# A change to a kernel

A Trainium2 kernel in Tile. Each change is traced through the code before it is run; then its result is given, and at the end why.

## The inputs

From the reference program:

~~~python
D_MODEL = 1024
BATCH = 1
SEQ = 2048
DEPTH = 2
CHUNK = 64
TM_HEAD = 64
TM_WIDTH = D_MODEL // 2
TM_HEADS = TM_WIDTH // TM_HEAD
TM_DECAY_RANK = 64
TM_AICL_RANK = 64
TM_LN_EPS = 64e-5
SC_WIDTH = D_MODEL // 2
SC_KERNEL = 3
CF_WIDTH = D_MODEL // 2
CF_KERNEL = 31
SSD_HEAD = 64
SSD_WIDTH = D_MODEL // 2
SSD_HEADS = SSD_WIDTH // SSD_HEAD
SSD_STATE = 128
SSD_GROUPS = 2
SSD_HPG = SSD_HEADS // SSD_GROUPS
SSD_CONV = 4
SSD_XBC = SSD_WIDTH + 2 * SSD_GROUPS * SSD_STATE
TM_COLS = 4 * TM_WIDTH + TM_DECAY_RANK + TM_AICL_RANK
SC_COLS = 4 * SC_WIDTH
EVEN_COLS = TM_COLS + SC_COLS
CF_COLS = 3 * CF_WIDTH
SSD_COLS = SSD_WIDTH + SSD_XBC + SSD_HEADS
ODD_COLS = CF_COLS + SSD_COLS
NORM_EPS = 1e-6
kernel_name = "hybrid_rwkv7_shortconv_conformer_ssd_trunk"
_first_inputs = setup_inputs
_narrow_inputs = setup_inputs
~~~

The reference program's inputs, by name, type and shape:

~~~text
x: float32 [1, 2048, 1024]
c: float32 [1, 1024]
ada_w: float32 [2, 1024, 3072]
ada_b: float32 [2, 3072]
norm_pre: float32 [2, 1024]
norm_post: float32 [2, 1024]
ev_w_in: float32 [1, 1024, 4224]
ev_w_out: float32 [1, 1024, 1024]
tm_mu: float32 [1, 2176]
tm_w0: float32 [1, 512]
tm_w2: float32 [1, 64, 512]
tm_a0: float32 [1, 512]
tm_a2: float32 [1, 64, 512]
tm_k_k: float32 [1, 8, 64]
tm_k_a: float32 [1, 8, 64]
tm_r_k: float32 [1, 8, 64]
tm_lnx_g: float32 [1, 512]
tm_lnx_b: float32 [1, 512]
sc_conv_w: float32 [1, 3, 512]
od_w_in: float32 [1, 1024, 3080]
od_w_out: float32 [1, 1024, 1024]
cf_conv_w: float32 [1, 31, 512]
cf_conv_b: float32 [1, 512]
cf_ln_g: float32 [1, 512]
cf_ln_b: float32 [1, 512]
ssd_conv_w: float32 [1, 4, 1024]
ssd_conv_b: float32 [1, 1024]
ssd_dt_bias: float32 [1, 8]
ssd_a_log: float32 [1, 8]
ssd_d: float32 [1, 8]
ssd_norm_g: float32 [1, 512]
~~~

## The kernel

This version passes the check below. Parts that the changes do not touch are left out, as marked.

~~~python
from contextlib import ExitStack
import numpy as np
import concourse.bass as bass
import concourse.tile as tile
from concourse import mybir
from concourse._compat import with_exitstack
F32 = mybir.dt.float32
F32R = mybir.dt.float32r
BF16 = mybir.dt.bfloat16
AF = mybir.ActivationFunctionType
ALU = mybir.AluOpType
AX = mybir.AxisListType
PSUM = bass.MemoryType.PSUM
DRAM = bass.MemoryType.DRAM
P = 128
D = 1024
KT = D // P
HALF = 1024
BL = 512
# ... lines 20 to 27 left out
_OFF = {}
# ... lines 29 to 34 left out
_COFF = {}
# ... lines 36 to 55 left out
class Job:
    def __init__(self, src, evac, pre=None, mm=None, keep=None, when=None):
        self.src, self.evac, self.pre, self.mm, self.keep, self.when = src, evac, pre, mm, keep, when
class Clock:
# ... lines 60 to 62 left out
    def spend(self, eng, op, args, kw):
        size = [int(np.prod(x.shape[1:])) for x in (*args, *kw.values()) if hasattr(x, "shape")]
        n = max(size, default=0)
        if eng == "P":
            per = 2 if op == "transpose" else 1 if kw["rhs"].dtype == F32R else 4
            n = P if op == "transpose" else int(np.prod(kw["rhs"].shape[1:]))
            self.now = self.chain = max(self.now, self.chain) + max(per * n, 64) / 2400
            return
        if eng == "D":
# ... lines 72 to 92 left out
class Core:
    def __init__(self, nc, clock):
        self.vector, self.scalar, self.gpsimd = (Metered(e, n, clock) for e, n in ((nc.vector, "V"), (nc.scalar, "A"), (nc.gpsimd, "G")))
        self.tensor, self.sync = Metered(nc.tensor, "P", clock), Metered(nc.sync, "D", clock)
class Feed:
    def __init__(self, trunk, order):
        self.trunk, self.jobs = trunk, [o[0] for o in order if not callable(o)]
        self.raw, self.w, self.made = [], {}, None
    def fetch(self):
        if self.jobs and len(self.raw) < 2 and (not self.jobs[0].when or self.jobs[0].when()):
            job = self.jobs.pop(0)
            self.raw.append((job, self.trunk.parts(job.src) if isinstance(job.src, list) else self.trunk.raw(job.src)))
    def prepare(self):
# ... lines 106 to 108 left out
        if self.raw and len(self.w) < 2:
            job, r = self.raw.pop(0)
            if isinstance(job.src, list):
                self.w[job] = r if job.mm else self.trunk.picked(r)
            else:
                w = self.trunk.split_w(r)
# ... lines 115 to 117 left out
class Trunk:
    def __init__(self, ctx, tc, I, out, T, dbg=None):
        self.clock, self.due, self.rings, self.inuse = Clock(), {}, {}, set()
        self.ctx, self.tc, self.nc, self.I, self.out, self.T = ctx, tc, Core(tc.nc, self.clock), I, out, T
        self.NH = T // HALF
        self.quick, self.ev, self.aux, self.bg, self.post, self.tail, self.urgent, self.slow = ([] for _ in range(8))
        self.held, self.waiting = False, 0
# ... lines 125 to 127 left out
        pool = lambda n, b, **k: ctx.enter_context(tc.tile_pool(name=n, bufs=b, **k))
        self.const = pool("const", 1)
        self.act = pool("act", 1)
        self.act_free = [self.act.tile([P, 2, KT * BL], F32R, name=f"act{n}") for n in range(2)]
        self.wp = pool("wp", 6)
        self.xp = pool("xp", 2)
        self.small = pool("small", 3)
        self.pp = pool("pp", 3, space=PSUM)
        self.tr = pool("tr", 2, space=PSUM)
# ... lines 137 to 139 left out
    def step(self, queue):
        held = False
        if queue:
            gen, c = queue[0], self.clock
            lag = self.lag[0 if queue is self.bg else 1 if queue is self.ev or queue is self.quick else 2 if queue is not self.slow else 3]
            if self.gated and (self.due.get(gen, 0) > c.now or c.lag("V") > (lag if queue is not self.slow else SLOWV) or c.lag("A") > 2 * lag or c.lag("G") > 4 * lag):
                return self.held
            c.chain = 0.0
            try:
                held = next(gen)
                self.due[gen] = c.chain and c.chain + self.slack[queue is self.bg]
            except StopIteration:
                self.due.pop(gen, None)
                queue.pop(0)
            c.chain = 0.0
        return held
    def evacuate(self, job, bl, ps, counts=True):
        rest = job.evac(bl, ps)
        if rest is not None:
            while next(rest, None) == "blocked":
                yield
            self.waiting -= counts
            yield
            yield from rest
        else:
            self.waiting -= counts
            yield
    def side(self):
        if self.urgent and not self.held:
            self.step(self.urgent)
        else:
            self.held = self.step(self.slow)
    def later(self, n, f):
        self.stores.append((self.ticks + n, f))
    def tick(self):
        self.ticks += 1
        while self.stores and self.stores[0][0] <= self.ticks:
            self.stores.pop(0)[1]()
        for queue in (self.bg, self.quick, self.ev, self.aux, self.post, self.tail):
            self.step(queue)
        self.side()
    def wait(self):
        self.clock.now += 0.2
        self.tick()
    def drain(self, *queues):
        while any(queues) or self.stores:
            self.wait()
    def ready(self, made, key):
        while key not in made:
# ... lines 189 to 198 stand in the diff
    def now(self, steps):
        while True:
            try:
                next(steps)
            except StopIteration as e:
                return e.value
            self.wait()
    def pause(self, n):
        for _ in range(1 if self.gated else n):
            yield
    def free(self, t):
        self.inuse.remove(id(t))
    def col(self, name, a=0, b=None):
        lo, hi = _OFF[name]
        return self.cp[:, lo + a:(hi if b is None else lo + b)]
    def cst(self, name):
        lo, hi = _COFF[name]
        return self.cc[:, lo:hi]
    def setup(self):
        nc, I = self.nc, self.I
        self.cp = self.const.tile([P, NCOL], F32, name="cp")
        nc.sync.dma_start(out=self.cp, in_=I["cols"])
        self.cc = self.const.tile([P, NCONST], F32, name="cc")
        nc.scalar.dma_start(out=self.cc, in_=I["consts"][:, :NCONST])
        self.ident = self.cst("ident")
        d = self.const.tile([P, 80], F32, name="derived")
        self.derived = d
        n = [0]
        def take(w):
            n[0] += w
            return d[:, n[0] - w:n[0]]
        V = nc.vector
        self.omu = take(17)
        V.tensor_scalar(out=self.omu, in0=self.col("mu"), scalar1=-1.0, scalar2=1.0, op0=ALU.mult, op1=ALU.add)
        self.hw0, self.ha0 = take(4), take(4)
        V.tensor_scalar(out=self.hw0, in0=self.col("w0"), scalar1=0.5, scalar2=None, op0=ALU.mult)
        V.tensor_scalar(out=self.ha0, in0=self.col("a0"), scalar1=0.5, scalar2=None, op0=ALU.mult)
        self.hka, self.omhka = take(4), take(4)
        V.tensor_scalar(out=self.hka, in0=self.col("k_a"), scalar1=0.5, scalar2=None, op0=ALU.mult)
        V.tensor_scalar(out=self.omhka, in0=self.col("k_a"), scalar1=-0.5, scalar2=1.0, op0=ALU.mult, op1=ALU.add)
        self.nkk = take(4)
        V.tensor_scalar(out=self.nkk, in0=self.col("k_k"), scalar1=-1.0, scalar2=None, op0=ALU.mult)
        self.lnxg8 = take(4)
        V.tensor_scalar(out=self.lnxg8, in0=self.col("lnx_g"), scalar1=8.0, scalar2=None, op0=ALU.mult)
        self.hsdb = take(8)
        V.tensor_scalar(out=self.hsdb, in0=self.col("sd_b"), scalar1=0.5, scalar2=None, op0=ALU.mult)
        self.hcfg, self.hcflb = take(4), take(4)
        V.tensor_scalar(out=self.hcfg, in0=self.col("cf_g"), scalar1=0.5, scalar2=None, op0=ALU.mult)
        V.tensor_scalar(out=self.hcflb, in0=self.col("cf_lb"), scalar1=0.5, scalar2=None, op0=ALU.mult)
        self.carry = self.const.tile([P, 17 + 8], F32, name="carry")
        V.memset(self.carry, 0.0)
        self.ones = self.const.tile([P, P], F32, name="ones")
        V.memset(self.ones, 1.0)
        self.nhalf = self.const.tile([P, 16], F32, name="nhalf")
        V.memset(self.nhalf, -0.5)
        self.gp = {}
        self.mod = [self.const.tile([P, 24], F32, name=f"mod{l}") for l in range(2)]
        self.gs = [self.const.tile([P, 16], F32, name=f"gs{l}") for l in range(2)]
        NBLK = self.T // BL
        self.y = [[self.dram.tile([4, 2, P, 2, BL], F32, name=f"y{l}_{b}") for b in range(NBLK)] for l in range(2)]
# ... lines 259 to 265 stand in the diff
        self.w1 = [[self.dram.tile([P, 2, BL], F32, name=f"w1_{j}_{z}") for z in range(2)] for j in range(24)]
        self.x1 = [self.dram.tile([P, D], F32, name=f"x1_{t}") for t in range(self.T // P)]
    def mod_tile(self, l, j, r):
        nc = self.nc
        m = self.mod[l][:, j:j + 1]
        nc.vector.scalar_tensor_tensor(out=r, in0=r, scalar=0.5, in1=self.cact, op0=ALU.mult, op1=ALU.mult, accum_out=m)
        nc.vector.tensor_tensor(out=m, in0=m, in1=self.col("ada_b", 24 * l + j, 24 * l + j + 1), op=ALU.add)
        if 8 <= j < 16:
            nc.vector.scalar_tensor_tensor(out=self.gs[l][:, j - 8:j - 7], in0=m, scalar=1.0,
                                           in1=self.col("norm_pre", 8 * l + j - 8, 8 * l + j - 7), op0=ALU.add, op1=ALU.mult)
        if j >= 16:
            nc.vector.tensor_tensor(out=self.gs[l][:, j - 8:j - 7], in0=m, in1=self.col("norm_post", 8 * l + j - 16, 8 * l + j - 15),
                                    op=ALU.mult)
    def modulation(self, l, tiles, spread):
        for j in tiles:
            r = self.raw(self.I["ada_w"][l, j], "h")
            for _ in range(spread):
                yield True
            self.mod_tile(l, j, r)
            yield
    def gate_row(self, l):
        nc = self.nc
        V = nc.vector
        gs = self.gs[l]
        dg = self.xp.tile([P, 8, P], F32, name="h")
        V.tensor_tensor(out=dg, in0=self.ident.unsqueeze(1).broadcast_to([P, 8, P]),
# ... lines 292 to 298 stand in the diff
            self.free(ps)
            yield True
        self.gp[l] = gp
    def raw(self, src, tag="x", pool=None, bufs=2):
        r = (pool or self.xp).tile([P, D], F32, name=tag, bufs=bufs)
        self.nc.sync.dma_start(out=r if len(src.shape) == 2 else r.rearrange("p (k t) -> p k t", k=src.shape[1]), in_=src)
        return r
    def split(self, hi, lo, raw, eng=None):
        self.nc.scalar.copy(out=hi, in_=raw)
        (eng or self.nc.gpsimd).tensor_tensor(out=lo, in0=raw, in1=hi.bitcast(F32), op=ALU.subtract)
    def w_tile(self):
        return self.wp.tile([P, 2, BL], F32R, name="w")
    def split_w(self, r):
        w = []
        for z in range(2):
            t = self.w_tile()
            self.split(t[:, 0], t[:, 1], r[:, z * BL:(z + 1) * BL])
            w.append(t)
        return w
    def keep_parts(self, parts, w):
        for z in range(2):
            self.nc.sync.dma_start(out=parts[z], in_=w[z].bitcast(F32))
    def picked(self, w):
        return lambda i, k: w[k // 4][:, i, (k % 4) * P:(k % 4 + 1) * P]
    def parts(self, src):
        w = []
        for part in src:
            t = self.w_tile()
            self.nc.sync.dma_start(out=t.bitcast(F32), in_=part)
            w.append(t)
# ... lines 329 to 352 stand in the diff
            self.nc.tensor.matmul(ps, lhsT=w(i, k), rhs=a[:, j, k * BL:(k + 1) * BL],
                                  start=(k == 0 and i + j == 0), stop=(k == KT - 1 and i == 1))
            yield
    def proj(self, ps, w, a, key):
        n = 0
        for k in range(KT):
            while self.slices.get(key, KT) <= k:
                self.wait()
            for _ in self.proj_part(ps, w, a, k):
                n += 1
                if n % self.pace == 0:
                    self.tick()
    def run_jobs(self, order, feed):
        more = lambda n: any(not callable(o) and o[2] == order[n][2] for o in order[n + 1:])
        for n, o in enumerate(order):
            if callable(o):
                o()
                continue
            job, bl, key = o
            while job not in feed.w:
                feed.fetch()
                feed.prepare()
                if job not in feed.w:
                    self.wait()
            a = self.ready(self.h, key)
            if job.pre:
                job.pre(bl)
            while self.waiting > 2:
                self.wait()
            ps = self.pp.tile([P, BL], F32, name="pp")
            feed.prepare()
            feed.fetch()
            self.clock.chain = 0.0
            if job.mm:
                job.mm(ps, feed.w[job], a)
            else:
                self.proj(ps, feed.w[job], a, key)
            del feed.w[job]
            if not more(n):
                self.act_free.append(a)
            self.waiting += 1
            self.ev.append(self.evacuate(job, bl, ps))
            if len(self.ev) == 1:
                self.step(self.ev)
    def norm_rows(self, x):
        self.scale_rows(x, (yield from self.row_norm(x, self.nc.vector)))
    def row_norm(self, x, eng):
# ... lines 400 to 408 left out
        self.rstd(ss, D, 1e-6)
        return ss
    def scale_rows(self, x, ss):
        for part in x if isinstance(x, tuple) else (x,):
            self.nc.scalar.mul(out=part, in_=part, mul=ss)
    def to_columns(self, l, a, xs, d0, nd, off, eng=None):
        nc = self.nc
        n = len(xs) * P
        ps = yield from self.take("tr", [P, BL], 2, True)
        for dd in range(nd):
            for q, x in enumerate(xs):
                nc.tensor.transpose(out=ps[:, dd * n + q * P:dd * n + (q + 1) * P], in_=self.part(x, d0 + dd), identity=self.ident)
        for dd in range(nd):
            d = d0 + dd
            o = slice(d * BL + off, d * BL + off + n)
            src, hi, lo = ps[:, dd * n:(dd + 1) * n], a[:, 0, o], a[:, 1, o]
            gain, shift = self.gs[l][:, d:d + 1], self.mod[l][:, d:d + 1]
            if l == 0 and n < BL:
                nc.vector.tensor_scalar(out=src, in0=src, scalar1=gain, scalar2=shift, op0=ALU.mult, op1=ALU.add)
            else:
                nc.scalar.activation(out=src, in_=src, func=AF.Identity, scale=gain, bias=shift)
            nc.scalar.copy(out=hi, in_=src)
            nc.vector.tensor_tensor(out=lo, in0=src, in1=hi.bitcast(F32), op=ALU.subtract)
        self.free(ps)
    def x_rows(self, l, t, x):
        src = self.I["x"][t * P:(t + 1) * P] if l == 0 else self.x1[t]
        if isinstance(x, tuple):
            for z in range(2):
                self.nc.sync.dma_start(out=x[z], in_=src[:, z * BL:(z + 1) * BL])
        else:
            self.nc.sync.dma_start(out=x, in_=src)
        return x
    def part(self, x, d):
# ... lines 442 to 444 left out
    def hblock(self, l, b, spread=1):
        xs, normed, a = [], 0, None
        def load(done):
            z = len(xs)
            if z <= min(done, 1) and (l == 0 or all(b * 4 + z * 2 + q in self.x_done[0] for q in range(2))):
                xs.append([self.x_rows(l, b * 4 + z * 2 + q, self.xp.tile([P, D], F32, name="h")) for q in range(2)])
# ... lines 451 to 457 left out
        for z in range(2):
            while normed <= z:
# ... lines 460 to 465 left out
            if z == 0:
                while not self.act_free:
# ... lines 468 to 477 left out
    def first_block(self, begun):
        nc, t = self.nc, self.t
        halves = lambda *names: [t.tile([P, BL], F32, name=name, bufs=names.count(name)) for name in names]
        c = halves("X", "pr")
        for z in range(2):
            nc.sync.dma_start(out=c[z][0:1], in_=self.I["c"][:, z * BL:(z + 1) * BL])
        flat = lambda x: x.rearrange("p a b c -> p (a b c)" if len(x.shape) == 4 else "p a b -> p (a b)")
        rows = lambda x, n: [flat(x)[:, q * D:(q + 1) * D] for q in range(n)]
        ring = rows(self.SC, 4) + [t.tile([P, D], F32, name="BK", bufs=2) for _ in range(2)]
        xs = rows(self.UV, 2) + rows(self.BKT, 2)
        for q in range(4):
            self.x_rows(0, q, xs[q])
        raws, ws, kept, second = [], [], [], self.act_tile()
        room = [second[:, j // 4, j % 4 * D:(j % 4 + 1) * D].rearrange("p (i n) -> p i n", i=2) for j in range(8)]
        def load_mod(j):
            r = ring[j % 6]
            nc.sync.dma_start(out=r, in_=self.I["ada_w"][0, j // 2 + 8 * (1 - j % 2)])
            return r
        def load_ahead(j):
            if j < 2 * KT:
                r[j] = load_mod(j)
                if j % 2:
                    for n, job in enumerate(begun):
                        if j // 2 == WSTEP[n]:
                            raws.append((j // 2, job, self.raw(job.src)))
# ... lines 503 to 507 left out
            ps = self.pp.tile([P, BL], F32, name="pp")
            nc.tensor.matmul(ps, lhsT=self.ones[0:1], rhs=c[z][0:1], start=True, stop=True)
            crow.append(ps)
        self.cact = self.const.tile([P, D], F32, name="gp")
# ... lines 512 to 518 left out
        tiles = [self.pp.tile([P, BL], F32, name="pp") for _ in range(3)] + [self.ch.tile([P, BL], F32, name="ch")]
        tiles += [self.yps.tile([P, BL], F32, name="yp") for _ in range(2)]
        done = [0] * len(begun)
        def products(end, tick=False):
            for n, w in enumerate(ws):
# ... lines 524 to 528 left out
        for d in range(KT):
            while raws and raws[0][0] < d:
                n, (_, job, raw) = len(ws), raws.pop(0)
                w = [self.w_tile() if n < 3 else room[2 * (n - 3) + z] for z in range(2)]
                for z in range(2):
                    self.split(w[z][:, 0], w[z][:, 1], raw[:, z * BL:(z + 1) * BL], nc.vector if z else None)
                ws.append(self.picked(w))
                kept.append((job.keep, w))
            for j in range(2 * d, 2 * d + 2):
                self.mod_tile(0, j // 2 + 8 * (1 - j % 2), r.pop(j))
                load_ahead(j + 6)
            yield from self.to_columns(0, a, xs, d, 1, 0, nc.gpsimd)
            products(d)
        self.clock.now = max(self.clock.now, *self.clock.t.values())
        self.h[0, 0] = a
        for n, job in enumerate(begun):
            for k in range(done[n], KT):
                list(self.proj_part(tiles[n], ws[n], a, k))
                if n:
                    self.tick()
            if job.pre:
                job.pre(0)
            self.waiting += n < 3
            self.ev.append(self.evacuate(job, 0, tiles[n], n < 3))
        for parts, w in kept:
            self.keep_parts(parts, w)
        self.act_free.append(second)
    def rstd(self, ss, n, eps):
        nc = self.nc
        nc.gpsimd.tensor_scalar(out=ss, in0=ss, scalar1=1.0 / n, scalar2=eps, op0=ALU.mult, op1=ALU.add)
        nc.gpsimd.tensor_tensor(out=ss, in0=ss, in1=self.nhalf[:, 0:1], op=ALU.pow)
    def w_out(self, l, dh, key):
        while not self.act_free:
            yield True
        self.h[key], self.slices[key] = self.act_tile(), 0
        for k in range(KT):
            while id(self.wo[l][dh][k]) not in self.parted:
                self.held = self.step(self.slow)
                yield True
            self.nc.sync.dma_start(out=self.h[key].bitcast(F32)[:, :, k * BL:(k + 1) * BL], in_=self.wo[l][dh][k])
            self.slices[key] = k + 1
            for _ in range(WOPACE):
                yield True
    def out_jobs(self, l, ts, dh, key):
        def evac(t, ps):
            A, V, G = self.nc.scalar, self.nc.vector, self.nc.gpsimd
            first = t not in self.begun
# ... lines 576 to 582 stand in the diff
                sq = yield from self.take("tA", [P, BL], 1, "blocked")
            o = yield from self.take("yo", [P, BL], 2, "blocked")
            if first:
                sq = o
            else:
                self.nc.sync.dma_start(out=o, in_=self.od[t])
            A.activation(out=sq, in_=ps, func=AF.Square, accum_out=self.begun[t][:, dh:dh + 1])
            if first:
                A.copy(out=o, in_=ps)
                def store():
                    self.nc.sync.dma_start(out=self.od[t], in_=o)
                    self.free(o)
                    self.kept.add(t)
                self.later(STORE, store)
                return
            self.free(sq)
            ss2, gp = self.begun.pop(t), self.ready(self.gp, l)
            ss = self.small.tile([P, 1], F32, name="ss")
            V.tensor_tensor(out=ss, in0=ss2[:, 0:1], in1=ss2[:, 1:2], op=ALU.add)
            self.rstd(ss, D, 1e-6)
            yield "blocked"
            own = slice(dh * BL, (dh + 1) * BL)
            V.scalar_tensor_tensor(out=ps, in0=ps, scalar=ss, in1=gp[:, own], op0=ALU.mult, op1=ALU.mult)
            V.tensor_tensor(out=x[:, own], in0=x[:, own], in1=ps, op=ALU.add)
            yield
            own = slice((1 - dh) * BL, (2 - dh) * BL)
            V.scalar_tensor_tensor(out=o, in0=o, scalar=ss, in1=gp[:, own], op0=ALU.mult, op1=ALU.mult)
            G.tensor_tensor(out=x[:, own], in0=x[:, own], in1=o, op=ALU.add)
            self.free(o)
# ... lines 612 to 617 stand in the diff
        return [(Job([self.y[l][t // 4][t % 4, z] for z in range(2)], evac, when=ready(t)), t, key) for t in ts]
    def y_store(self, l, b, j, o):
        hi = yield from self.take("yh", [P, BL], 1 if l == 0 else 2, dtype=F32R)
        lo = o.bitcast(F32R)
        self.nc.scalar.copy(out=hi, in_=o)
        self.nc.vector.tensor_tensor(out=lo, in0=o, in1=hi.bitcast(F32), op=ALU.subtract)
        def store():
            for i, part in enumerate((hi, lo)):
                self.nc.sync.dma_start(out=self.y[l][b][:, j // 4, :, i, j % 4 * P:(j % 4 + 1) * P].rearrange("q p n -> p q n"),
                                       in_=part.bitcast(F32).rearrange("p (q n) -> p q n", q=4))
            self.free(o)
            self.free(hi)
            self.ystores[l][b] += 1
        self.later(STORE, store)
    def even_setup(self):
        nc = self.nc
        p = self.st
        self.SC = p.tile([P, 16, 2, P], F32, name="SC")
        self.AR = p.tile([P, 16, P], F32, name="AR")
        self.BKT = p.tile([P, 16, 2, CH], F32, name="BKT")
        self.UV = p.tile([P, 16, 2, CH], F32, name="UV")
        self.scal = p.tile([P, 16, 2], F32, name="scal")
        self.PL = p.tile([P, 16], F32, name="PL")
        self.reset = p.tile([P, BL], BF16, name="reset")
        nc.vector.memset(self.reset, 1.0)
        nc.vector.memset(self.reset[:, 0:BL:CH], 0.0)
        self.steps, self.y_live, self.decays = 0, 0, 0
        self.lora = p.tile([P, 2, BL], F32R, name="lora")
        self.w2 = [[] for _ in range(4)]
        self.S = [None] * 4
        for g in range(4):
            s = p.tile([P, CH], F32, name=f"S{g}", bufs=2)
            nc.vector.memset(s, 0.0)
            self.S[g] = s
    def mixed(self, ps, ti, tag):
        nc = self.nc
        q = self.t.tile([P, BL + 1], F32, name="q")
        nc.scalar.activation(out=q[:, 1:BL + 1], in_=ps, func=AF.Copy, scale=self.col("mu", ti, ti + 1))
        nc.gpsimd.tensor_copy(q[:, 0:1], self.carry[:, ti:ti + 1])
        nc.gpsimd.tensor_copy(self.carry[:, ti:ti + 1], q[:, BL:BL + 1])
        o = yield from self.take(tag, [P, BL], 2, "blocked")
        nc.vector.scalar_tensor_tensor(out=o, in0=ps, scalar=self.omu[:, ti:ti + 1], in1=q[:, 0:BL], op0=ALU.mult, op1=ALU.add)
        return o
    def even(self, b):
        A = self.nc.scalar
        V = self.nc.vector
        lo, hi = slice(0, 64), slice(64, 128)
        def J(ti, evac, pre=None):
            return Job(self.w0[ti], evac, pre) if b else Job(self.I["w_in0"][ti], evac, pre, keep=self.w0[ti])
        def evac_wda(bl, ps):
            while self.decays:
                yield "blocked"
            self.decays = 4
            o = yield from self.mixed(ps, 16, "tG")
            A.activation(out=o[lo], in_=o[lo], func=AF.Tanh)
            yield
            w, a = self.lora[:, 0], self.lora[:, 1]
            A.copy(out=w[lo], in_=o[lo])
            A.copy(out=a[hi], in_=o[hi])
            V.tensor_tensor(out=w[hi], in0=o[lo], in1=w.bitcast(F32)[lo], op=ALU.subtract)
            V.tensor_tensor(out=a[lo], in0=o[hi], in1=a.bitcast(F32)[hi], op=ALU.subtract)
# ... lines 679 to 691 left out
    def rwkv_jobs(self, blk, u, J, written):
# ... lines 693 to 695 left out
        mult, add = ALU.mult, ALU.add
# ... lines 697 to 704 left out
        def decay(bl):
            p, pc = place(bl)
            w2 = self.w2[p]
            if not w2:
                raw = t.tile([P, P], F32, name="w2a2")
                nc.sync.dma_start(out=raw, in_=self.I["w2a2"][:, p * P:(p + 1) * P])
                yield
                w2[:] = [self.st.tile([P, P], F32R, name=f"{n}{p}") for n in ("wh", "ah", "wal")]
                for r in range(2):
                    for half in R:
                        A.copy(out=w2[r][half], in_=raw[R[r]])
                    V.tensor_tensor(out=w2[2][R[r]], in0=raw[R[r]], in1=w2[r].bitcast(F32)[R[r]], op=ALU.subtract)
                yield
            while not written or bl and BK[0] is None:
                yield
            lw = yield from self.take("tA", [P, BL])
            ps = yield from self.take("tr", [P, BL], 2)
# ... lines 722 to 728 left out
            pt = t.tile([P, 8, CH + 1], F32, name="tP", bufs=2)
# ... lines 730 to 735 left out
            ps = yield from self.take("tr", [P, BL], 2)
            TE.matmul(ps, lhsT=w2[1], rhs=self.lora[:, 1], start=True, stop=False)
            TE.matmul(ps, lhsT=w2[2][R[1]], rhs=self.lora[R[1], 1], start=False, stop=True)
            th = t.tile([P, BL], F32, name="tD", bufs=2)
# ... lines 740 to 748 left out
        def evac_k(bl, ps):
            p, pc = place(bl)
            while E[bl] is None:
                yield "blocked"
            km = yield from self.mixed(ps, 4 + p, "tG")
            kap = kp[bl] = yield from self.take("sc", [P, BL], 2, "blocked")
            A.mul(out=kap, in_=km, mul=self.nkk[:, pc])
            sq = yield from self.take("tA", [P, BL], 1, "blocked")
# ... lines 757 to 760 left out
            bk = BK[bl] = t.tile([P, 8, P], F32, name="BK", bufs=2)
# ... lines 762 to 767 left out
        def norm(bl, sq):
            yield
            ps = yield from self.take("tr", [P, 4, 2], 2)
# ... lines 771 to 774 left out
            ss = self.small.tile([P, 4, 2], F32, name="kss", bufs=2)
# ... lines 776 to 785 left out
        def scores(bl, rm):
            p, pc = place(bl)
            for c4 in range(2):
                c0 = bl * 8 + c4 * 4
                while self.steps < unit - 4 + c4 * 4:
# ... lines 791 to 799 left out
                while normed[bl] is None:
# ... lines 801 to 806 left out
                while any(id(ps) in self.inuse for ps in self.rings[0, "tr"][-2:]):
                    yield
                pss = []
                for r in range(2):
                    ps = yield from self.take("tr", [P, 4, P], 2)
# ... lines 812 to 825 left out
            for r in range(2):
                ps = yield from self.take("tr", [P, 8, CH], 2)
# ... lines 828 to 838 left out
        def value(bl, vm):
            ps = yield from self.take("tr", [P, BL], 2)
            TE.matmul(ps, lhsT=self.cst("onesbd"), rhs=kf[bl], start=True, stop=True)
            yield
            o = bv[bl] = t.tile([P, BL], F32, name="bv", bufs=2)
            V.tensor_tensor(out=o, in0=ps, in1=vm, op=mult)
            self.free(ps)
            ps = yield from self.take("tr", [P, 4, 2, CH], 2)
# ... lines 847 to 856 left out
        def evac_g(bl, ps):
            gm = yield from self.mixed(ps, 12 + 2 * u + bl, "tG")
            th = yield from self.take("tA", [P, BL], 1, "blocked")
            A.activation(out=th, in_=gm, func=AF.Tanh, scale=0.5)
            yield
            o = sg[bl] = t.tile([P, BL], F32, name="sg", bufs=2)
# ... lines 863 to 870 left out
    def wkv(self, b, u, bv, sg, valued, turned):
        while len(valued) < 2 or len(turned) < 2:
            yield
        while self.y_live:
# ... lines 875 to 882 left out
    def inverse(self):
# ... lines 884 to 886 left out
        X = t.tile([P, 16, 32], F32, name="X")
        nc.sync.dma_start(out=X.rearrange("p j t -> p (j t)"), in_=self.I["consts"][:, NCONST:NCONST + 512])
        mult, add = ALU.mult, ALU.add
        TT = t.tile([P, 32, 32], F32, name="BK", bufs=2)
        quad = [(1 - q // 2, q % 2, slice(q * 32, q * 32 + 32)) for q in range(4)]
        for hd, blk, rows in quad:
            src = SC[rows, :, hd, blk * 32:blk * 32 + 32].rearrange("p c t -> p t c").unsqueeze(2).broadcast_to([32, 32, 2, 16])
            V.transpose(out=TT[rows], in_=src)
# ... lines 895 to 908 left out
        ps = yield from self.take("tr", [P, 16, 32], 2)
        XF = t.tile([P, 32, 16, 2], F32, name="BK", bufs=2)
        V.tensor_tensor(out=XF, in0=X.rearrange("p j t -> p t j").unsqueeze(3).broadcast_to([P, 32, 16, 2]),
                        in1=self.cst("parity").unsqueeze(1).unsqueeze(1).broadcast_to([P, 32, 16, 2]), op=mult)
        XT = t.tile([P, 32, 2, 16], F32, name="BK", bufs=2)
# ... lines 914 to 926 left out
        ps = yield from self.take("tr", [P, 16, 32], 2)
# ... lines 928 to 934 left out
    def wkv_step(self, u, c, yp):
        nc = self.nc
        V, G, TE = nc.vector, nc.gpsimd, nc.tensor
        SC, AR, UV, BKT = self.SC, self.AR, self.UV, self.BKT
# ... lines 939 to 943 left out
        sp = [self.small.tile([P, CH], F32, name=f"sp{bl}", bufs=2) for bl in range(2)]
# ... lines 945 to 955 left out
        z = self.small.tile([P, 2, CH], F32, name="z", bufs=2)
# ... lines 957 to 969 left out
        for bl in range(2):
            p = 2 * u + bl
            sn = self.st.tile([P, CH], F32, name=f"S{p}", bufs=2)
# ... lines 973 to 977 left out
    def wkv_out(self, b, u, yp, bv, sg):
        nc = self.nc
        V, A, G, TE = nc.vector, nc.scalar, nc.gpsimd, nc.tensor
        add, mult = ALU.add, ALU.mult
# ... lines 982 to 1005 left out
        for z in range(2):
# ... lines 1007 to 1009 left out
            ps = yield from self.take("tr", [P, 4, P], 2)
# ... lines 1011 to 1019 left out
        for bl in range(2):
            V.tensor_tensor(out=o[bl], in0=o[bl], in1=bv[bl], op=add)
            yield
            while sg[bl] is None:
# ... lines 1024 to 1027 left out
    def shortconv_jobs(self, b, g, J):
        nc = self.nc
        V, A, G = nc.vector, nc.scalar, nc.gpsimd
        add, mult = ALU.add, ALU.mult
# ... lines 1032 to 1035 left out
        def evac_h(bl, ps):
            hs[bl] = yield from self.take("tG", [P, BL], 2, "blocked")
            A.copy(out=hs[bl], in_=ps)
        def evac_c(bl, ps):
# ... lines 1040 to 1044 left out
            acc = us[bl] = yield from self.take("sc", [P, BL], 2, "blocked")
# ... lines 1046 to 1051 left out
        def evac_g(bl, ps):
            th = yield from self.take("tA", [P, BL], 1, "blocked")
# ... lines 1054 to 1061 left out
    def odd_setup(self):
# ... lines 1063 to 1077 left out
        s = p.tile([P, BL], F32, name="S", bufs=2)
        V.memset(s, 0.0)
        self.S = s
    def odd(self, b):
        W = lambda ti: self.w1[ti]
        st = {"B": [None] * 2, "C": [None] * 2, "sz": [None] * 4, "co": [None] * 4, "cg": [None] * 4}
        jobs = [Job([self.wdt], lambda bl, ps: self.evac_dt(b, st, ps), mm=self.mm_dt, when=lambda: id(self.wdt) in self.parted)]
# ... lines 1085 to 1088 left out
        def last(bl, ps, f=jobs[-1].evac):
# ... lines 1090 to 1100 left out
        def last(bl, ps, f=cf[-1].evac):
# ... lines 1102 to 1104 left out
        for job in jobs[1:] + cf:
            job.when = lambda job=job: all(id(part) in self.parted for part in job.src)
        return [(job, 0, (1, b)) for job in jobs + cf]
    def evac_gate(self, out, j, ps, tag):
        out[j] = th = yield from self.take(tag, [P, BL], 4, "blocked")
        self.nc.scalar.activation(out=th, in_=ps, func=AF.Tanh, scale=0.5)
        self.nc.vector.scalar_tensor_tensor(out=th, in0=th, scalar=1.0, in1=ps, op0=ALU.add, op1=ALU.mult)
    def evac_glu(self, st, g, ps):
        st["th"] = yield from self.take("tA", [P, BL], 1, "blocked")
        self.nc.scalar.activation(out=st["th"], in_=ps, func=AF.Tanh, scale=0.5)
    def evac_val(self, st, g, ps):
        nc = self.nc
        V, A = nc.vector, nc.scalar
        u = yield from self.take("u", [P, BL + 30], 2, "blocked")
# ... lines 1119 to 1123 left out
    def conv31(self, st, g, u):
        nc = self.nc
        V, A, G = nc.vector, nc.scalar, nc.gpsimd
        add, mult = ALU.add, ALU.mult
        w = lambda j: self.cfw[:, 4 * j + g:4 * j + g + 1]
        acc = st["co"][g] = self.t.tile([P, BL], F32, name="co", bufs=4)
# ... lines 1130 to 1136 left out
    def conf_out(self, b, st):
        nc = self.nc
        V, A, G, TE = nc.vector, nc.scalar, nc.gpsimd, nc.tensor
        add, mult = ALU.add, ALU.mult
# ... lines 1141 to 1144 left out
        for q in range(4):
            ps = yield from self.take("tr", [P, BL], 2)
# ... lines 1147 to 1156 left out
            x = t.tile([P, BL], F32, name="xn", bufs=4)
# ... lines 1158 to 1161 left out
        for g in range(4):
            ps = yield from self.take("tr", [P, BL], 2)
# ... lines 1164 to 1168 left out
            th = t.tile([P, BL], F32, name="pr", bufs=2)
# ... lines 1170 to 1177 left out
    def evac_xbc(self, j, st, ps):
        nc = self.nc
        V, A, G = nc.vector, nc.scalar, nc.gpsimd
        add, mult = ALU.add, ALU.mult
        t = self.t
        u = t.tile([P, BL + 3], F32, name="u4", bufs=2)
# ... lines 1184 to 1186 left out
        acc = t.tile([P, BL], F32, name="sx" if j < 4 else "sB" if j < 6 else "sC", bufs=2)
# ... lines 1188 to 1192 left out
        th = t.tile([P, BL], F32, name="th", bufs=2)
# ... lines 1194 to 1203 left out
    def xs_t(self, st, j, x):
        yield from self.pause(5)
        ps = yield from self.take("tr", [P, 4, P], 2)
# ... lines 1207 to 1214 left out
    def split_dt(self, r):
# ... lines 1216 to 1221 left out
        nc.sync.dma_start(out=self.wdt, in_=w.bitcast(F32))
# ... lines 1223 to 1229 left out
    def evac_dt(self, b, st, ps):
        raw = yield from self.take("tA", [16, BL], 1, "blocked")
        self.nc.scalar.copy(out=raw, in_=ps[0:16])
        self.aux.append(self.ssd_dt(b, st, raw))
    def ssd_dt(self, b, st, raw):
        nc = self.nc
        V, A, G, TE = nc.vector, nc.scalar, nc.gpsimd, nc.tensor
        add, mult = ALU.add, ALU.mult
        t = self.t
        yield from self.pause(8)
        ps = yield from self.take("tr", [P, 4, 16], 2)
        for q in range(4):
            TE.transpose(out=ps[:, q], in_=raw[:, q * P:(q + 1) * P], identity=self.ident[0:16, 0:16])
        self.free(raw)
# ... lines 1244 to 1247 left out
        mk = lambda n, bufs=1: t.tile([P, 4, 8], F32, name=n, bufs=bufs)
# ... lines 1249 to 1267 left out
        ps = yield from self.take("tr", [P, 4, 8], 2)
        TE.matmul(ps, lhsT=self.cst("tri"), rhs=da, start=True, stop=True)
# ... lines 1270 to 1273 left out
        ps = yield from self.take("tr", [32, P], 2)
# ... lines 1275 to 1284 left out
    def ssd_chunk(self, b, q, st):
        nc = self.nc
        V, A, G, TE = nc.vector, nc.scalar, nc.gpsimd, nc.tensor
        add, mult, sub = ALU.add, ALU.mult, ALU.subtract
        t = self.t
        while "ad" not in st or not st.get("xT_done") or st["C"][1] is None:
# ... lines 1291 to 1296 left out
        rep = t.tile([P, 8, P], F32, name="rep", bufs=2)
        nc.sync.dma_start(out=rep, in_=ad[q * 8:(q + 1) * 8].unsqueeze(0).broadcast_to([P, 8, P]))
        ps = yield from self.take("tr", [P, 4, P], 2)
# ... lines 1300 to 1337 left out
        sn = self.st.tile([P, BL], F32, name="S", bufs=2)
# ... lines 1339 to 1347 left out
        while st["sz"][3] is None:
            yield
        ps = yield from self.take("tr", [P, BL], 2)
# ... lines 1351 to 1355 left out
        if q == 3:
            for z in sz:
                self.free(z)
        sq = t.tile([P, BL], F32, name="th", bufs=2)
        ss = self.small.tile([P, 1], F32, name="ss")
        A.activation(out=sq, in_=y, func=AF.Square, accum_out=ss)
        self.rstd(ss, SSDW, 4e-6)
        yield from self.pause(4)
        A.mul(out=y, in_=y, mul=ss)
        yield from self.pause(4)
        ps = yield from self.take("tr", [P, 4, P], 2)
        for j in range(4):
            TE.transpose(out=ps[:, j], in_=y[:, j * P:(j + 1) * P], identity=self.ident)
        yield
        o = yield from self.take("yo", [P, 4, P], 2)
        V.tensor_tensor(out=o, in0=ps, in1=self.col("sd_ng").unsqueeze(2).broadcast_to([P, 4, P]), op=mult)
        self.free(ps)
        hi = yield from self.take("yh", [P, BL], 2, dtype=F32R)
        flat = o.rearrange("p j n -> p (j n)")
        A.copy(out=hi, in_=flat)
        V.tensor_tensor(out=flat.bitcast(F32R), in0=flat, in1=hi.bitcast(F32), op=sub)
        def store():
            for i, part in enumerate((hi.bitcast(F32), flat)):
                nc.sync.dma_start(out=self.y[1][b][q, 1, :, i], in_=part)
            self.free(o)
            self.free(hi)
            self.ystores[1][b] += 1
        self.later(STORE, store)
        yield
LAG = 3.0, 2.0, 2.0, 2.0
PACE = 2, 4
SLACK = (0.2, 0.4),
EARLY = 7
AHEAD0 = 8
BEGUN = 6
WSTEP = 0, 0, 1, 2, 3, 4
SSDW = 512
WOPACE, STORE, SLOWV = 3, 8, 8.0
def tile_trunk(ctx, tc, I, out, T):
    k = Trunk(ctx, tc, I, out, T)
    k.setup()
    NB = T // BL
    with ExitStack() as e:
        k.st = e.enter_context(tc.tile_pool(name="st0", bufs=1))
        k.t = e.enter_context(tc.tile_pool(name="t0", bufs=1))
        k.even_setup()
# ... lines 1402 to 1408 stand in the diff
            return (lambda: k.urgent.append(k.w_out(l, dh, key))), k.out_jobs(l, ts, dh, key)
        ahead = lambda l, b, spread=1: [lambda: k.urgent.append(k.hblock(l, b, spread))]
        def put(block, at, what):
            n = [i for i, o in enumerate(block) if not callable(o) and o[2][0] != "wo"][at - 1] + 1 if at else 0
            while n < len(block) and (callable(block[n]) or block[n][2][0] == "wo"):
# ... lines 1414 to 1421 stand in the diff
        at = 1, 4, 5, 7, 8, 10, 11, 13, 14, 14, 19, 21, 23, 25
        for p, o in zip(at, [load[0], *jobs[0], load[1], *jobs[1][:4]]):
            put(blocks[-1], p, [o])
        put(blocks[-1], 32, ahead(1, 0, 2))
        blocks[-1] += jobs[1][4:]
        order = sum(blocks, [])
        blocks = [k.odd(b) for b in range(NB)]
        tiles = lambda b: range(4 * b, 4 * b + 4)
        at = 1, 3, 5, 7, 9, 9, 12, 13, 15, 16
        for b, (l, ts) in enumerate([(0, tiles(2)), (0, tiles(3)), (1, tiles(0)), (1, tiles(1))]):
            last = b == NB - 1
            load, jobs = zip(*[outs(l, ts if not dh or not last else range(4, 4 * NB), dh) for dh in range(2)])
            for p, o in zip(at, [load[0], *jobs[0], load[1], *jobs[1][:4]]):
                put(blocks[b], p, [o])
            if not last:
                put(blocks[b], at[-1], ahead(1, b + 1, 2))
            if b == 1:
                put(blocks[1], 23, [lambda: k.slow.append(k.gate_row(1))])
        again, first = outs(1, range(8, 4 * NB), 0)
        blocks[-1] += [again, *jobs[1][4:8], *first[:4]] + [j for two in zip(jobs[1][8:], first[4:]) for j in two]
        order1 = sum(blocks, [])
        feed = Feed(k, order + order1)
        k.run_jobs(order, feed)
        k.drain(k.ev, k.quick, k.aux, k.urgent, k.bg, k.post, k.tail)
    with ExitStack() as e:
        k.st = e.enter_context(tc.tile_pool(name="st1", bufs=1))
        k.t = e.enter_context(tc.tile_pool(name="t1", bufs=1))
        k.odd_setup()
        k.gated, k.pace = False, PACE[1]
        k.run_jobs(order1, feed)
        k.drain(k.ev, k.quick, k.aux, k.bg, k.post, k.tail)
    return k
def lay_out(inputs):
    a = {n: np.asarray(v) for n, v in inputs.items()}
    f = {}
    f["x"] = np.ascontiguousarray(a["x"][0])
    tiles = lambda w: np.ascontiguousarray(w.reshape(KT, P, w.shape[1] // P, P).transpose(2, 1, 0, 3)).reshape(-1, P, D)
    f["ada_w"] = np.ascontiguousarray(a["ada_w"].transpose(0, 2, 1)).reshape(2, 24, P, D)
    f["c"] = a["c"]
    f["w_in0"] = tiles(a["ev_w_in"][0])
    w = a["od_w_in"][0]
    pad = np.zeros((D, 112), np.float32)
    w = np.concatenate([w, w[:, -8:], pad], 1)
    f["w_in1"] = tiles(w)
    w = np.stack([a["ev_w_out"][0], a["od_w_out"][0]])
    f["w_out"] = np.ascontiguousarray(w.reshape(2, KT, P, 2, BL).transpose(0, 3, 2, 1, 4)).reshape(2, 2, P, KT * BL)
# ... lines 1468 to 1470 left out
    parts = {
# ... lines 1472 to 1478 left out
    f["cols"] = np.concatenate([parts[n] for n, _ in _COLS], 1)
    f["consts"] = host_constants()
    return {n: np.ascontiguousarray(v, dtype=np.float32) if v.dtype == np.float32 else v for n, v in f.items()}
def kernel(**inputs):
    import concourse.bacc as bacc
    from concourse.bass_utils import run_bass_kernel_spmd
    T = inputs["x"].shape[1]
    nc = bacc.Bacc("TRN2", target_bir_lowering=False, num_devices=1, dynamic_dma_scratch_size=256)
    arrays, I = {}, {}
    for n, v in lay_out(inputs).items():
        arrays[f"in_{n}_dram"] = v
        I[n] = nc.dram_tensor(f"in_{n}_dram", v.shape, mybir.dt.from_np(v.dtype), kind="ExternalInput").ap()
    out = nc.dram_tensor("out_0_dram", (T, D), F32, kind="ExternalOutput").ap()
    with tile.TileContext(nc) as tc, ExitStack() as ctx:
        tile_trunk(ctx, tc, I, out, T)
    r = run_bass_kernel_spmd(nc, [arrays], core_ids=[0])
    return r.results[0]["out_0_dram"].reshape(1, T, D)
~~~

## The check

Each version is built for the chip and then run in the instruction-level simulator with its race detector on. The run must end, and the outputs must be finite and agree with the reference within bounds. A version can fail by a data race, a semaphore race, a deadlock, NaN or inf, wrong values, a read of memory that it has not written, or a refusal by the build. The simulator fills memory that was never written with NaN and refuses most reads of bytes that still belong to an earlier tile. Tile gives a tile its slot at its first write; tiles of one tag take their slots in the order in which the code first writes them, while other ready work may be reordered; a deadlock over slots is found when the kernel is built.

## Change 1, to the kernel above

~~~diff
--- before.py
+++ after.py
@@ -189,10 +189,10 @@
             self.wait()
         return made[key]
     def take(self, name, shape, bufs=1, busy=None, dtype=F32):
-        ring = self.rings.setdefault((id(self.t) if name != "tr" else 0, name), [])
+        ring = self.rings.setdefault((id(self.t) if name not in ("tr", "x") else 0, name), [])
         while len(ring) >= bufs and id(ring[-bufs]) in self.inuse:
             yield busy
-        t = self.tr.tile(shape, F32, name=name) if name == "tr" else self.t.tile(shape, dtype, name=name, bufs=bufs)
+        t = {"tr": self.tr, "x": self.xp}[name].tile(shape, F32, name=name) if name in ("tr", "x") else self.t.tile(shape, dtype, name=name, bufs=bufs)
         ring.append(t)
         self.inuse.add(id(t))
         return t
@@ -259,7 +259,7 @@
         self.wo = [[[self.dram.tile([P, 2, BL], F32, name=f"wo{l}_{dh}_{k}") for k in range(KT)] for dh in range(2)] for l in range(2)]
         self.od = [self.dram.tile([P, BL], F32, name=f"od{t}") for t in range(self.T // P)]
         self.oss = self.const.tile([P, 16, 2], F32, name="oss")
-        self.kept, self.parted = set(), set()
+        self.kept, self.parted, self.stored, self.begun_split = set(), set(), 0, 0
         self.begun, self.x_done, self.ystores = {}, [set(), set()], [[0] * NBLK for _ in range(2)]
         self.w0 = [[self.dram.tile([P, 2, BL], F32, name=f"w0_{j}_{z}") for z in range(2)] for j in range(33)]
         self.wdt = self.dram.tile([P, 2, BL], F32, name="wdt")
@@ -292,7 +292,7 @@
                         in1=gs[:, 8:16].unsqueeze(2).broadcast_to([P, 8, P]), op=ALU.mult)
         gp = self.const.tile([P, D], F32, name="gp")
         for hb in range(2):
-            ps = yield from self.take("tr", [P, BL], 2)
+            ps = yield from self.take("tr", [P, BL], 2, True)
             for q in range(4):
                 nc.tensor.matmul(ps[:, q * P:(q + 1) * P], lhsT=self.ones, rhs=dg[:, hb * 4 + q], start=True, stop=True)
             V.tensor_copy(gp[:, hb * BL:(hb + 1) * BL], ps)
@@ -329,24 +329,32 @@
         return w
     def presplit(self, tiles):
         for src, parts in tiles:
-            lo = self.raw(src)
+            lo = yield from self.take("x", [P, D], 2)
+            self.nc.sync.dma_start(out=lo if len(src.shape) == 2 else lo.rearrange("p (k t) -> p k t", k=src.shape[1]), in_=src)
             if parts is self.wdt:
                 yield True
                 self.split_dt(lo)
+                self.free(lo)
                 self.parted.add(id(parts))
                 yield
                 continue
-            hi = self.xp.tile([P, D], F32, name="x")
+            hi = yield from self.take("x", [P, D], 2)
             yield True
-            yield
             for z in range(2):
                 own = slice(z * BL, (z + 1) * BL)
                 self.split(hi[:, own].bitcast(F32R), lo[:, own].bitcast(F32R), lo[:, own])
-                yield
-            for z in range(2):
-                for i, part in enumerate((hi, lo)):
-                    self.nc.sync.dma_start(out=parts[z][:, i], in_=part[:, z * BL:(z + 1) * BL])
-                self.parted.add(id(parts[z]))
+            def store(parts=parts, hi=hi, lo=lo):
+                for z in range(2):
+                    for i, part in enumerate((hi, lo)):
+                        self.nc.sync.dma_start(out=parts[z][:, i], in_=part[:, z * BL:(z + 1) * BL])
+                    self.parted.add(id(parts[z]))
+                self.stored += 1
+                self.free(hi)
+                self.free(lo)
+            self.later(STORE, store)
+            self.begun_split += 1
+            yield
+            while self.stored < self.begun_split:
                 yield
     def proj_part(self, ps, w, a, k):
         for i, j in ((0, 0), (0, 1), (1, 0)):
@@ -576,7 +584,7 @@
             if first:
                 self.begun[t] = self.oss[:, t % 16]
             else:
-                x = self.x_rows(l, t, self.xp.tile([P, D], F32, name="x"))
+                x = self.x_rows(l, t, (yield from self.take("x", [P, D], 2, "blocked")))
                 while t not in self.kept:
                     yield "blocked"
                 self.kept.remove(t)
@@ -612,6 +620,7 @@
             def store():
                 self.nc.sync.dma_start(out=self.x1[t] if l == 0 else self.out[t * P:(t + 1) * P], in_=x)
                 self.x_done[l].add(t)
+                self.free(x)
             self.later(STORE, store)
             yield
         ready = lambda t: lambda: self.ystores[l][t // 4] == KT
@@ -1402,7 +1411,6 @@
         blocks = [k.even(b) for b in range(NB)]
         list(k.first_block([o[0] for o in blocks[0][:BEGUN]]))
         blocks[0] = blocks[0][BEGUN:]
-        k.slow += [k.modulation(0, range(16, 24), 1), k.modulation(1, range(24), 1), k.gate_row(0)]
         keys = iter(range(4 * NB))
         def outs(l, ts, dh):
             key = "wo", next(keys)
@@ -1414,8 +1422,9 @@
                 n += 1
             block[n:n] = what
         split_wo = lambda l: [(I["w_out"][l, dh][:, k2 * D:(k2 + 1) * D], k.wo[l][dh][2 * k2:2 * k2 + 2]) for dh in range(2) for k2 in range(KT // 2)]
-        split_w = [(I["w_in1"][j], k.w1[j]) for j in range(24)] + [(I["w_in1"][24], k.wdt)]
-        put(blocks[1], 0, [lambda: k.slow.append(k.presplit(split_wo(0) + split_w + split_wo(1)))])
+        split_w = [(I["w_in1"][24], k.wdt)] + [(I["w_in1"][j], k.w1[j]) for j in (*range(16, 24), *range(12, 16), *range(12))]
+        put(blocks[1], 0, [lambda: k.slow.extend(
+            [k.presplit(split_wo(0) + split_w[:13]), k.modulation(0, range(16, 24), 1), k.modulation(1, range(24), 1), k.gate_row(0), k.presplit(split_w[13:] + split_wo(1))])])
         for b in range(NB - 1):
             put(blocks[b], AHEAD0, ahead(0, b + 1))
         load, jobs = zip(*[outs(0, range(8), dh) for dh in range(2)])
~~~

### Trace

1. The hunks, in order.
 - `take`: name "x" joins "tr" with ring key `(0, name)` and draws from `self.xp`, whose tag "x" has 2 slots.
 - `setup`: two counters, `stored` and `begun_split`, both 0.
 - `gate_row`: `take("tr", ..., True)` now yields True while it is blocked.
 - `presplit`: `lo` and `hi` come from `take("x", [P, D], 2)`. The stores of the parts move into a closure delayed by `STORE` = 8 ticks, which also frees both tiles. The generator then waits on the two counters.
 - `out_jobs`: `x` is taken with "blocked" and freed in its delayed store.
 - Main: the slow queue gets nothing before block 1, where it receives five generators: `split_wo(0)` plus the first 13 entries of `split_w`, modulation of layer 0 columns 16..23, modulation of layer 1, `gate_row(0)`, and the other 12 plus `split_wo(1)`.

2. `take`: `{"tr": self.tr, "x": self.xp}[name].tile(shape, F32, name=name)`. The dictionary is indexed only under the `if`, so other names keep `self.t`. The tag is the name, so an "x" tile shares its two slots with those of `raw`. Shape and dtype are the old ones ([P, D] F32, 4 KiB per partition), and the pool has not grown. Key 0 keeps the ring across the change from pool t0 to t1, which a `presplit` alive in both phases requires. The ring retains its tiles, so an `id` cannot be reused by a new tile.

3. `presplit`, first trip (`split_wo(0)[0]`). The ring is empty, so `lo` and `hi` are taken at once and the DMA writes `lo`. After `yield True`, `split` on each half copies to `hi` and subtracts in place into `lo`; both halves of both tiles are therefore written before any store reads them. `begun_split` is 1 and `stored` is 0. Eight ticks on, the closure issues four DMAs, adds both parts to `parted`, makes `stored` 1 and frees both tiles. The closure binds `parts`, `hi` and `lo` as default arguments, so the next trip does not rebind them.

4. Is `parted` set before a reader of those DRAM parts is emitted? `parted.add` follows the store DMAs inside the closure, and the readers (`w_out`, and `job.when` for w1) test `parted`. Tile sees store then load on the DRAM tile and orders them by semaphore. The Trainium skill warns that DMAs on one queue are not ordered by the queue itself; here the tracked dependency carries the order. Closed.

5. The wdt trip is now the ninth of the first generator: `lo` is taken, `yield True`, `split_dt(lo)`, `free(lo)`, `continue`. It counts in neither counter, so they stay equal. A middle trip, for example number 15, starts with `stored == begun_split`. The two `presplit` generators stand in one FIFO queue, so the second starts after the first has ended. On the last trip the store comes from `tick`, whose `stores` list is FIFO because every delay is 8. The counters cannot stall.

6. Do "x" tiles outside the ring make a slot cycle? `Feed.fetch` still calls `trunk.raw`, which writes an "x" tile between the first write of `lo` and that of `hi`. Say `lo` has slot A and raw 1 has B; raw 2 then waits for B. Raw 1 is released by its split into `w` tiles, which earlier matmuls free without needing `hi`. Raw 2 follows likewise, `hi` gets B, and `lo` is released by its store. A store emitted after a blocked raw is ready work and may go ahead of it. No edge returns to the blocked tile.

7. Can the ring block itself in Python? Suppose an out evacuation holds `x1` as the newest entry when `presplit` takes `lo`. The ring ends `[x1, lo]` and `hi` waits on `x1`. A second evacuation waits on `x1` too. `tick` pops stores first, then steps `self.ev`, then `side()`. The evacuation would take `x2` first and the ring would end `[lo, x2]`. `hi` would then wait on `lo`, which only its own generator frees: an endless build. This needs `presplit` still alive when `dh` = 1 evacuations run, since only the branch with `first` false takes an `x`.

8. Timing of that overlap. The second load sits at position 14 of the last even block and its first four jobs at 19, 21, 23, 25. A job has 24 matmuls and a tick every 2, hence 12 ticks. Blocks 1 and 2 have about 33 jobs each, about 790 ticks. Block 3 up to there has about 27 more jobs, about 320. Roughly 1,100 ticks pass, more with waits. The slow queue needs 41 tiles at about 11 ticks, 450, plus 32 modulation tiles at 2 steps, 64, plus a few for the gate: about 520. Gating can stretch this, but slow work has limit `SLOWV` = 8.0 on V against 2.0 for evacuations, and the same A and G factors, so V alone stops it less readily. Urgent generators take some ticks. About half the span is spare, so the overlap is possible but not expected. The `Clock.lag` body is left out.

9. Is the delayed modulation in time? `out_jobs` calls `self.ready(self.gp, l)` inside a generator; a missing key would tick and re-enter that running generator. `gate_row(0)` now follows 21 tiles and 32 modulation tiles, about 300 slow ticks, against 1,100. `hblock(1, 0)` is queued at position 32 of the last block and needs `mod[1]` and `gs[1]`, later still. Layer 0 columns 0..15 come from `first_block`'s `mod_tile` calls, and 16..23 serve only the gate. Both close by the same margin.

10. Tag "gp" in `const` has one slot, shared by `cact` and the gate rows. All `mod_tile` reads of `cact` precede `gate_row(0)` in the FIFO, so the new tile's write waits on finished readers only. The "h" tiles of modulation alternate with those of `hblock`; each is consumed by one vector instruction needing nothing of `hblock`. No cycle.

11. `gate_row` with True: while "tr" is busy, `held` is True and urgent work pauses. The printed urgent holder, `to_columns`, takes and frees `ps` without a yield between, so it cannot be the paused holder. Other holders are in queues that `tick` still steps.

12. `out_jobs`: `x` is taken as "blocked", and `evacuate` yields on that. The store's DMA is emitted before `free(x)`, so the last reader precedes reuse, and `x_done` still follows the store. The reordered w1 list covers 16..23, 12..15, 0..11, which is all 24, plus wdt; the slices `[:13]` and `[13:]` cover all 25 without overlap.

13. Weighing: no certain fault appears. The riskiest new access is `hi = yield from self.take("x", [P, D], 2)` beside the evacuations' `x`. It closes only because the slow queue starts at `put(blocks[1], 0, ...)`, about 1,100 ticks ahead of the first such evacuation with about 520 of work. If gating eats that margin, an endless build comes first. A pass is the forecast, with a hang as the main alternative.

Verdict before the run: it passes the check (chance of passing: 64 in 100).

### Result

The version passed the check.

## Why change 1 passed

A near version deadlocked:

~~~text
DeadlockException: Deadlock detected!
Tile X_7226 (needed by I-7227, InstDMACopy from kernel.py::91) is waiting for a slot of tag 'X' (without tag= or offset=, a tile's tag is its name) of pool 't0' (bufs=1); all of that tag's slots are held by X_5742.
Tile gp_5363 (needed by I-5369, InstTensorCopy from kernel.py::91) is waiting for a slot of tag 'gp' (without tag= or offset=, a tile's tag is its name) of pool 'const' (bufs=1); all of that tag's slots are held by gp_351.
Tile h_7565 (needed by I-7566, InstDMACopy from kernel.py::91) is waiting for a slot of tag 'h' (without tag= or offset=, a tile's tag is its name) of pool 'xp' (bufs=2); all of that tag's slots are held by h_7259, h_7261.
[cut]
~~~

From that version to this one:

~~~diff
--- before.py
+++ after.py
@@ -1425,5 +1425,5 @@
         split_w = [(I["w_in1"][24], k.wdt)] + [(I["w_in1"][j], k.w1[j]) for j in (*range(16, 24), *range(12, 16), *range(12))]
         put(blocks[1], 0, [lambda: k.slow.extend(
-            [k.presplit(split_wo(0)), k.modulation(0, range(16, 24), 1), k.gate_row(0), k.presplit(split_w), k.modulation(1, range(24), 1), k.presplit(split_wo(1))])])
+            [k.presplit(split_wo(0) + split_w[:13]), k.modulation(0, range(16, 24), 1), k.modulation(1, range(24), 1), k.gate_row(0), k.presplit(split_w[13:] + split_wo(1))])])
         for b in range(NB - 1):
             put(blocks[b], AHEAD0, ahead(0, b + 1))
~~~

The weak point is tag `gp` of pool `const`, which has one slot. `cact` takes it in `first_block`, and every `mod_tile` reads it through `in1=self.cact`. `gate_row` then makes another `gp` tile, first written by `V.tensor_copy(gp[...], ps)`. That write cannot have the slot until the last `cact` read is done.

The passing line queues `k.modulation(0, ...)`, `k.modulation(1, range(24), 1)` and only then `k.gate_row(0)`. The slow queue steps only `queue[0]`, so all 32 modulation reads are emitted before the gate's write.

The near version put `gate_row(0)` before `presplit(split_w)` and `modulation(1, ...)`. Twenty-four later reads thus still kept the old tile alive. Its message shows it: `gp_5363`, needed by an `InstTensorCopy`, waits for the slot held by `gp_351`, very likely `cact`. The waits on `X_7226` and `h_7565` are probably the rest of the cycle: modulation's rows need `h` slots. The message is cut, so that link is likely, not shown.

The deciding rule is that a slot passes on at the new tile's first write, after the old tile's last reader. It comes from how Tile allots slots, and the message agrees. The kernel before the change kept the same order, with both modulations ahead of `gate_row(0)`.

On a chip. No chip run of this version is shown, and a pass in the simulator leaves that open.

The trace in hindsight. Step 10 decided it: "All `mod_tile` reads of `cact` precede `gate_row(0)` in the FIFO" is the protection that the near version lacked.

Step 6 is false where it says "`Feed.fetch` still calls `trunk.raw`, which writes an "x" tile". `presplit` starts in `blocks[1]`, where `J` gives `self.w0[ti]`, a list, so `fetch` calls `parts` and writes `w` tiles; the output jobs have list sources too. Its cycle had no raw tile to begin with.

Recounted, step 8 holds: 8 + 25 + 8 = 41 tiles, 32 modulation tiles, 66 × 12 = 792 and 27 × 12 = 324 ticks. It is an estimate resting on the left-out `Clock.lag`. The pass settles that the ring stall of step 7 did not occur in this build.

To carry over. When generators in a FIFO queue are reordered, list for each single-slot tag every later read of the old tile, and check that they are all emitted before the new tile's first write.
